# A change to a kernel

A Trainium2 kernel in Tile. Each change is traced through the code before it is run; then its result is given, and at the end why.

## The inputs

From the reference program:

~~~python
D_MODEL = 1024
BATCH = 1
SEQ = 256
DEPTH = 2
GRID_W = 64
CTX_LEN = 256
HEAD_DIM = 64
ROPE_BASE = 10000.0
EPS = 1e-6
NA_HEADS = 8
NA_WIN_ROWS = 8
NA_WIN_COLS = 16
NA_QCOLS = 16
NA_KCOLS = 32
NA_WIDTH = NA_HEADS * HEAD_DIM
SSM_HEADS = 16
SSM_HEADDIM = 64
SSM_D_INNER = SSM_HEADS * SSM_HEADDIM
SSM_STATE = 128
SSM_GROUPS = 2
SSM_CONV = 5
SSM_CONV_CH = SSM_D_INNER + 2 * SSM_GROUPS * SSM_STATE
SCAN_CHUNK = 128
SWA_HEADS = 8
SWA_KV_HEADS = 2
SWA_WINDOW = 128
SWA_BLOCK = 128
SWA_Q = SWA_HEADS * HEAD_DIM
SWA_KV = SWA_KV_HEADS * HEAD_DIM
RET_HEADS = 8
RET_QK_DIM = 64
RET_V_DIM = 128
RET_QK = RET_HEADS * RET_QK_DIM
RET_V = RET_HEADS * RET_V_DIM
EVEN_IN = 3 * NA_WIDTH + SSM_D_INNER + SSM_CONV_CH + 2 * SSM_HEADS
EVEN_OUT = NA_WIDTH + SSM_D_INNER
ODD_IN = SWA_Q + 2 * SWA_KV + 2 * RET_QK + 2 * RET_V
ODD_OUT = SWA_Q + RET_V
D_FF = 2816
N_EXPERTS = 8
TOP_K = 2
D_FF_EXPERT = 3584
kernel_name = "hybrid_diffusion_prefix_backbone"
~~~

The reference program's inputs, by name, type and shape:

~~~text
x: float32 [1, 256, 1024]
c: float32 [1, 1024]
ctx: float32 [1, 256, 1024]
c_ctx: float32 [1024]
ada_w: float32 [2, 1024, 6144]
ada_b: float32 [2, 6144]
norm_attn_g: float32 [2, 1024]
norm_ffn_g: float32 [2, 1024]
ev_w_in: float32 [1, 1024, 4128]
ev_w_out: float32 [1, 1536, 1024]
na_rpb: float32 [1, 8, 15, 31]
ssm_conv_w: float32 [1, 5, 1, 1536]
ssm_conv_b: float32 [1, 1536]
ssm_dt_bias: float32 [1, 2, 16]
ssm_a_log: float32 [1, 2, 16]
ssm_d: float32 [1, 16]
ssm_norm_g: float32 [1, 1024]
ffn_w1: float32 [1, 1024, 2816]
ffn_w3: float32 [1, 1024, 2816]
ffn_w2: float32 [1, 2816, 1024]
od_w_in: float32 [1, 1024, 3840]
od_w_out: float32 [1, 1536, 1024]
swa_sink: float32 [1, 8]
ret_log_decay: float32 [1, 2, 8]
ret_gn_g: float32 [1, 1024]
ret_gn_b: float32 [1, 1024]
moe_router: float32 [1, 1024, 8]
moe_w1: float32 [1, 8, 1024, 3584]
moe_w3: float32 [1, 8, 1024, 3584]
moe_w2: float32 [1, 8, 3584, 1024]
final_g: float32 [1024]
~~~

## The kernel

This version passes the check below. Parts that the changes do not touch are left out, as marked.

~~~python
import math
from contextlib import ExitStack
import numpy as np
import concourse.bass as bass
import concourse.tile as tile
from concourse import mybir
from concourse._compat import with_exitstack
F32 = mybir.dt.float32
F32R = mybir.dt.float32r
I32 = mybir.dt.int32
AF = mybir.ActivationFunctionType
ALU = mybir.AluOpType
AX = mybir.AxisListType
PSUM = bass.MemoryType.PSUM
P = 128
D = 1024
KD = 8
# ... lines 18 to 22 left out
def _const_tables():
# ... lines 24 to 27 left out
    row = (t // 64).astype(np.float32)
# ... lines 29 to 34 left out
    e8 = np.arange(8)
# ... lines 36 to 43 stand in the diff
        "cC": [("perm", p == (r // 64) * 64 + (r % 64 + 32) % 64), ("m0", np.where(p > r, NEG, 0.0).T),
# ... lines 45 to 61 left out
def _blocks(w):
    K, M = w.shape
    return w.reshape(K // P, P, M // P, P).transpose(2, 0, 1, 3).reshape(-1, P, P)
def _tiles(blocks):
    n = blocks.shape[0]
    assert n % 8 == 0
    return np.ascontiguousarray(blocks.reshape(n // 8, 8, P, P).transpose(0, 2, 1, 3)).reshape(n // 8, P, 1024)
def _cols(v):
    return v.reshape(-1, P).T
def prepare(x, c, ctx, c_ctx, ada_w, ada_b, norm_attn_g, norm_ffn_g,
# ... lines 72 to 75 left out
    cat = np.concatenate
    A = {}
# ... lines 78 to 105 left out
    A["f13"] = _tiles(_blocks(f))
    A["f2"] = _tiles(_blocks(ffn_w2[0]))
# ... lines 108 to 114 stand in the diff
    wq = wo[:512].reshape(2, 4, 64, D).transpose(1, 0, 2, 3).reshape(512, D)
    A["ods"] = _tiles(_blocks(wq))
# ... lines 117 to 120 left out
    c0 = np.clip(qc - 8, 0, 48)
# ... lines 122 to 133 left out
VOFF = {}
# ... lines 135 to 139 left out
@with_exitstack
# ... lines 141 to 158 stand in the diff
    nc.sync.dma_start(scc, A["cc"])
    for i in range(2):
# ... lines 161 to 168 stand in the diff
    def vc(n):
        o, w = VOFF[n]
        return vec[:, o:o + w]
    ident, ones = C("ident"), C("ones")
    def dump(name, ap):
        if dbg is not None and name in dbg:
            nc.gpsimd.dma_start(dbg[name], ap)
# ... lines 176 to 181 stand in the diff
        v = t[:, :n]
        if len(shape) == 2:
            v = v.rearrange("p (a b) -> p a b", a=shape[0])
        return v
    def pg(shape, name, dt=F32):
        return pool[0].tile(shape, dt, tag="pg", name=name, bufs=NPG)
    class Act:
        def __init__(self, n, name, dt=F32):
# ... lines 190 to 206 stand in the diff
            self.ap = ap
            self.tiles = {}
        def block(self, i):
# ... lines 210 to 213 left out
            hi, lo = self.tiles[t]
            return hi[:, j * P:(j + 1) * P], lo[:, j * P:(j + 1) * P]
    def mm3(o, wh, wl, xh, xl, first, last):
        T.matmul(o, wh, xh, start=first, stop=False)
        T.matmul(o, wh, xl, start=False, stop=False)
        T.matmul(o, wl, xh, start=False, stop=last)
# ... lines 220 to 227 stand in the diff
            T.matmul(pa[32 * c:32 * c + 32, :], scc[:, k, :], raw[:, part * 512:(part + 1) * 512],
# ... lines 229 to 235 stand in the diff
            T.transpose(pt[:, b * n:(b + 1) * n], sb[:n, b * P:(b + 1) * P], ident[:n, :n])
        o, _ = VOFF["adab%d" % l]
        for hi, half in enumerate(halves):
            for s in range(2):
                def view(ap):
                    return ap.rearrange("p (part half b) -> p half part b", part=2, half=2)[:, half]
                src = pt[:, 0:4 * n].rearrange("p (b half part t) -> p t half part b", b=4, half=len(halves),
                                               part=2)[:, s, hi]
# ... lines 244 to 251 left out
        pa = bank("ada")
# ... lines 253 to 271 left out
        while lg not in bgdone:
# ... lines 273 to 278 left out
        V.tensor_scalar(r, pst, scale, EPS, op0=ALU.mult, op1=ALU.add)
        G.tensor_tensor(r, r, mhalf[:, :n], op=ALU.pow)
        return r
    def diag_bcast(o, r, n):
        dg = hp([P, 4, P], "dg")
# ... lines 284 to 300 stand in the diff
    def norm_apply(l, w, s, k, pb, hf):
# ... lines 302 to 309 left out
    def norm_k(l, w, s, k, pb, hH, hL):
# ... lines 311 to 313 left out
        split(hH(k, *r), hL(k, *r), hf)
    def norm(l, w, s, hH, hL):
# ... lines 316 to 336 stand in the diff
                for s in range(2):
                    norm_k(0, 0, s, k, pbs[s], hH, hL)
        ws = Stream(A["evx"])
# ... lines 340 to 347 left out
        pps = [bank(), bank()]
# ... lines 349 to 353 left out
        def proj(m):
            pp = bank()
            proj_mm(ws, m, 8, hH, hL, pp, 0, 512)
            tick()
            return pp
        for m in range(2, 8):
            evac_q(m, proj(m))
        vt = xT[:, 0:4, :]
        for half in range(2):
# ... lines 363 to 377 left out
        pts = [xT[:, 4 + 2 * i:6 + 2 * i, :].rearrange("p a b -> p (a b)").rearrange("p (a b) -> p a b", a=4)
               for i in range(2)]
        def scores(o, t, rr, q0, k0, k1):
            q, k = (q0, q0 + P), (k0, k1)
            T.matmul(o, qH(t, *q)[rr], kH(t, *k)[rr], start=True, stop=False)
            T.matmul(o, qH(t, *q)[rr], kL(t, *k)[rr], start=False, stop=False)
            T.matmul(o, qL(t, *q)[rr], kH(t, *k)[rr], start=False, stop=True)
# ... lines 385 to 390 stand in the diff
                    bias = pool[0].tile([P, 2, 256], F32, tag="nab", name="nab", bufs=2)
                    nc.sync.dma_start(bias, A["nab"][h].rearrange("p (q k) -> p q k", q=2))
                    PT = pts[hh]
                    for qt in range(2):
                        sc = bank("ax")
                        scores(sc, t, rr, 256 + qt * P, 0, 512)
# ... lines 397 to 407 stand in the diff
                    sc = bank("ax")
                    for qt in range(2):
                        scores(sc[:, qt * 256:qt * 256 + 256], t, rr, qt * P, 0, 256)
# ... lines 411 to 447 stand in the diff
        S.activation(na, row[:, 0:32], AF.Exp)
        V.tensor_scalar(w1, u, 1.0, None, op0=ALU.add)
        S.activation(ln, w1, AF.Ln)
        V.reciprocal(rc, w1)
        V.tensor_scalar(w1, w1, 1.0, None, op0=ALU.subtract)
        V.tensor_tensor(u, u, w1, op=ALU.subtract)
        V.tensor_tensor(u, u, rc, op=ALU.mult)
        V.tensor_tensor(ln, ln, u, op=ALU.add)
        V.scalar_tensor_tensor(dt, x, 0.0, ln, op0=ALU.max, op1=ALU.add)
        V.scalar_tensor_tensor(av, dt, -1.0, na[:, None, :].to_broadcast([P, 4, 32]), op0=ALU.mult, op1=ALU.mult)
        pst = bank("ax")
        psv = pst[:, :384].rearrange("p (c k) -> p c k", c=4)
        for c in range(4):
# ... lines 461 to 467 stand in the diff
        V.tensor_copy(acj, psv[:, :, 0:32])
        pac = bank("ax")
        for d in range(2):
            for c in range(4):
                T.matmul(pac[32 * d:32 * d + 32, c * P:(c + 1) * P], av[:, c, :], C("tge" if d else "tle"),
                         start=True, stop=True)
# ... lines 474 to 493 stand in the diff
        for _ in na_it:
# ... lines 495 to 502 left out
        def hb(ap):
# ... lines 504 to 506 left out
        def conv_tail(m):
            if m >= 10:
                S.activation(CT[:, m - 10, :], cacc(m), AF.Silu, bias=cvb[:, m:m + 1])
# ... lines 510 to 516 stand in the diff
# ... lines 517 to 569 left out
                V.tensor_tensor(cbf[:, :, g, :], ptv, C("tle")[:, None, :].to_broadcast([P, 4, P]), op=ALU.mult)
                V.tensor_tensor(cbb[:, :, g, :], ptv, C("tge")[:, None, :].to_broadcast([P, 4, P]), op=ALU.mult)
# ... lines 572 to 622 left out
        for _ in s1:
# ... lines 624 to 627 left out
        for _ in s2:
# ... lines 629 to 639 left out
        for m in range(6):
            pp = bank()
# ... lines 642 to 655 stand in the diff
    def ffn0(hH, hL):
        ws = Stream(A["f13"])
# ... lines 658 to 675 left out
        ws = Stream(A["f2"])
        for m in range(7):
# ... lines 678 to 689 stand in the diff
    def layer1(hH, hL):
# ... lines 691 to 694 left out
        ws = Stream(A["odx"])
# ... lines 696 to 708 left out
        def evac_rk(m, pp):
            S.activation(rkT(m), pp, AF.Copy, scale=0.125)
            rope(rkT(m, 256), rkT(m, 256))
        pps = [bank(), bank()]
# ... lines 713 to 718 left out
        evac_rk(0, pps[1])
        def proj(m, a):
# ... lines 721 to 730 stand in the diff
            split(qH[:, m, :], qL[:, m, :], q[:, 1])
# ... lines 732 to 738 stand in the diff
                    k = kp * 2 + k2
                    cs = slice(k2 * 384, (k2 + 1) * 384)
# ... lines 741 to 745 left out
            for t in range(4):
# ... lines 747 to 749 left out
                else:
                    S.activation(rv[t][:, n * 384 - P:n * 384 + 256], pv[t][:, :384], AF.Copy)
        sH, sL = pg([P, 4, 256], "sH", F32R), pg([P, 4, 256], "sL", F32R)
# ... lines 753 to 762 stand in the diff
                        T.matmul(sc, qH[rr, t, q], kH[rr], start=True, stop=False)
                        T.matmul(sc, qH[rr, t, q], kL[rr], start=False, stop=False)
                        T.matmul(sc, qL[rr, t, q], kH[rr], start=False, stop=True)
                        mr = slice(384, 512) if qt == 0 else slice(256, 384)
                        V.tensor_tensor(sc[:, mr], sc[:, mr], C("m%d" % qt), op=ALU.add)
                        sm = sm_([5], "sm1")
# ... lines 769 to 789 stand in the diff
        lt = pg([P, 8, 64], "lt")
        def lgam(dst, src, n):
# ... lines 792 to 804 left out
        for d in range(2):
            for jt in range(2):
                S.activation(jd[:, d, jt, :], lg[:, d * 8:d * 8 + 8], AF.Exp,
                             scale=C("jb" if d else "jf")[:, jt:jt + 1])
        dec = [pg([P, 2, 2, 256], "dec") for _ in range(4)]
        def decay(h):
# ... lines 811 to 813 left out
            V.scalar_tensor_tensor(ef, C("rb"), lg[:, 8 + h:9 + h], ef, op0=ALU.mult, op1=ALU.add)
            S.activation(ef, ef, AF.Exp)
# ... lines 816 to 826 stand in the diff
            rq = hp([P, 256], "rqt")
            S.activation(rq, pp[:, 256:], AF.Copy)
# ... lines 829 to 832 left out
        for _ in sw:
            pass
        Q = []
        for d in range(2):
            qd = pg([P, 4, 256], "qd")
            for t in range(4):
                e = hp([P, 256], "qe")
                S.activation(e, C("im" if d else "ip1"), AF.Exp, scale=lgp[:, d * 4 + t:d * 4 + t + 1])
                G.tensor_tensor(qd[:, t, :], rqT[:, t, :], e, op=ALU.mult)
# ... lines 842 to 848 stand in the diff
        Hr = pg([P, 2, 512], "hr")
# ... lines 850 to 913 left out
        for _ in rt:
            pass
        wo = Stream(A["ods"])
        for m in range(8):
            pp = bank()[:, :256]
            for k in range(4):
                wh, wl = wo.block(m * 4 + k)
# ... lines 921 to 923 left out
        for m in range(8):
            pp = bank()[:, :256]
# ... lines 926 to 932 stand in the diff
        nc.sync.dma_start(held["cM"], A["cM"])
# ... lines 934 to 937 left out
        hTok = mp.tile([P, 2, 2, D], F32R, name="hTok", bufs=1)
# ... lines 939 to 966 left out
        V.tensor_tensor(sel, oh1, oh2, op=ALU.add)
# ... lines 968 to 977 left out
        V.tensor_tensor(mx[4], mx[2], mx[0], op=ALU.subtract)
        S.activation(mx[4], mx[4], AF.Exp)
        V.tensor_scalar(mx[5], mx[4], 1.0, None, op0=ALU.add)
        V.reciprocal(mx[5], mx[5])
        V.tensor_tensor(mx[4], mx[4], mx[5], op=ALU.mult)
        V.tensor_tensor(oh1, oh1, bc(mx[5]), op=ALU.mult)
        V.tensor_tensor(oh2, oh2, bc(mx[4]), op=ALU.mult)
        V.tensor_tensor(gate, oh1, oh2, op=ALU.add)
# ... lines 986 to 999 left out
        V.tensor_tensor(pm3, rows(key), colb(key), op=ALU.is_gt)
        V.tensor_tensor(pr3, rows(key), colb(key), op=ALU.is_equal)
        V.tensor_tensor(pr3, pr3, C("lt8").rearrange("p (a b) -> p a b", a=8), op=ALU.mult)
        V.tensor_tensor(pr3, pr3, pm3, op=ALU.add)
        V.tensor_reduce(rank, pr3, axis=AX.X, op=ALU.add)
        V.tensor_tensor(pm3, colb(iota8), rows(rank), op=ALU.is_equal)
# ... lines 1006 to 1023 left out
            oh = mp.tile([P, 2, 2, P], F32R, tag="oh", name="oh", bufs=2)
# ... lines 1025 to 1040 left out
        def xg128():
            xt = mp.tile([P, 2, KD, P], F32R, tag="xg", name="xg", bufs=4)
            return [xt[:, 0], xt[:, 1]]
# ... lines 1044 to 1059 stand in the diff
        fills = []
# ... lines 1061 to 1063 left out
        def prep(specs, blocks, later):
            oh, ohT = mk_oh(specs)
            for k in range(KD):
                if later:
                    fills.append(lambda k=k: gather_k(oh, blocks, k))
# ... lines 1069 to 1099 stand in the diff
                g = mp.tile([P, 512], F32, tag="g", name="g", bufs=2)
                if len(blk) == 2:
                    S.activation(g, hb[b][0], AF.Silu)
                    V.tensor_tensor(g, g, hb[b][1], op=ALU.mult)
                else:
                    g3 = mp.tile([64, 512], F32, tag="g3", name="g3", bufs=2)
                    S.copy(g[0:64], hb[b][0][64:128])
                    V.tensor_tensor(g[0:64], g[0:64], hb[b][0][0:64], op=ALU.add)
                    S.activation(g[0:64], g[0:64], AF.Silu)
# ... lines 1109 to 1123 stand in the diff
                    split(gh.rearrange("p a b -> p (a b)"), gl_.rearrange("p a b -> p (a b)"), pt)
                    gT.append([gh, gl_])
# ... lines 1126 to 1140 stand in the diff
            for half in range(2):
                yh = mp.tile([P, 512], F32R, tag="yh", name="yh", bufs=2)
                yl = mp.tile([P, 512], F32R, tag="yl", name="yl", bufs=2)
                yhv, ylv = (yh, yl) if len(src[half].shape) == 2 else (two(yh), two(yl))
                S.activation(yhv, src[half], AF.Copy, scale=gsl[:, gi:gi + 1])
                V.scalar_tensor_tensor(ylv, src[half], gsl[:, gi:gi + 1], yhv.bitcast(F32),
                                       op0=ALU.mult, op1=ALU.subtract)
                def comb(m, yh=yh, yl=yl, half=half):
                    pt = bank("ada")
                    for i in range(2):
                        ms = slice((2 * m + i) * P, (2 * m + i + 1) * P)
                        o = pt[:, i * 256:i * 256 + 256]
                        T.matmul(o, yh[:, ms], ohT, start=True, stop=False)
                        T.matmul(o, yl[:, ms], ohT, start=False, stop=True)
                    for i in range(2):
                        resid(1, 5, 4 * half + 2 * m + i, pt[:, i * 256:i * 256 + 256], 1)
                for m in range(2):
                    fills.append(lambda m=m, comb=comb: comb(m))
# ... lines 1159 to 1161 left out
        def w_of(p):
            if p == 0:
                return (lambda c, i: A["m13"][0, c, i]), (lambda c, i: A["m2"][0, c, i])
            return w_dyn(nc.values_load(idxi[0:1, p:p + 1], engines=(mybir.EngineType.SP,), min_val=0, max_val=7))
        def spec(p, base=0.0, gi=None, io=iota):
            return (io, col(slp, p), base, col(gtp, p), p if gi is None else gi)
        xs, ohTs = {}, {}
        xs[0], xs[2] = xg128(), xg128()
        ohTs[0], ohTs[2] = prep([spec(0), spec(2)], [xs[0], xs[2]], False)
        def prep_b():
# ... lines 1172 to 1241 stand in the diff
        V.tensor_copy(base, C("caps"))
        V.tensor_tensor(ov, cntp, base, op=ALU.is_gt)
# ... lines 1244 to 1250 left out
        with tc.For_i(0, nov, 1):
# ... lines 1252 to 1269 left out
            xf = xg128()
            ohF, = prep([(iota, lambda t: sm[:, 19, t:t + 1], sm[:, 20, 1:2], lambda t: sm[:, 19, 2 + t:3 + t], 9)],
                        [xf], False)
# ... lines 1273 to 1284 stand in the diff
            V.scalar_tensor_tensor(o, xT[:, k, 256:], vc("fin")[:, k:k + 1], pb, op0=ALU.mult, op1=ALU.mult)
            nc.sync.dma_start(out[:, k, :], o)
    with tc.tile_pool(name="pgp", bufs=1) as pgp:
# ... lines 1288 to 1290 left out
            h = ffn0(*h)
# ... lines 1292 to 1301 stand in the diff
def kernel(**inputs):
# ... lines 1303 to 1313 left out
~~~

## The check

Each version is built for the chip and then run in the instruction-level simulator with its race detector on. The run must end, and the outputs must be finite and agree with the reference within bounds. A version can fail by a data race, a semaphore race, a deadlock, NaN or inf, wrong values, a read of memory that it has not written, or a refusal by the build. The simulator fills memory that was never written with NaN and refuses most reads of bytes that still belong to an earlier tile. Tile gives a tile its slot at its first write; tiles of one tag take their slots in the order in which the code first writes them, while other ready work may be reordered; a deadlock over slots is found when the kernel is built.

## Change 1, to the kernel above

~~~diff
--- before.py
+++ after.py
@@ -36,8 +36,8 @@
     def row_(v):
         return np.broadcast_to(np.asarray(v)[None, :], (P, len(v)))
     groups = {
-        "ca": [("ident", p == r), ("ones", np.ones((P, P))), ("tle", p <= r), ("tge", p >= r),
-               ("ugt", p > r), ("ult", p < r)],
+        "ca": [("ident", p == r), ("ones", np.ones((P, P))), ("ult", p < r)],
+        "ct": [("tle", p <= r), ("tge", p >= r), ("ugt", p > r)],
         "cA": [("rf", np.maximum(i - j, 0).reshape(P, 512)), ("rb", np.maximum(j - i, 0).reshape(P, 512))],
         "cB": [("ip1", row_(t + 1)), ("im", row_(256 - t)), ("cos", np.concatenate([cos] * 4, axis=0)),
                ("sin", np.concatenate([-sin, sin, -sin, sin], axis=0))],
@@ -108,7 +108,7 @@
     w = od_w_in[0]
     q, k, v, rq, rk, rv, rg = np.split(w, np.cumsum([512, 128, 128, 512, 512, 1024])[:].tolist(), axis=1)
     q = q.reshape(D, 2, 4, 64).transpose(0, 2, 1, 3).reshape(D, 512)
-    A["odx"] = _tiles(_blocks(cat([k, rk, q, rq, rg], axis=1)))
+    A["odx"] = _tiles(_blocks(cat([k, rk[:, :P], q, rk[:, P:], rq, rg], axis=1)))
     vv = cat([v, rv], axis=1)
     A["odv"] = vv.reshape(4, 2, P, 3, 384).transpose(3, 0, 2, 1, 4).reshape(12, P, 768)
     wo = od_w_out[0]
@@ -141,18 +141,22 @@
 def tile_backbone(ctx: ExitStack, tc: tile.TileContext, A, out, upto=99, dbg=None):
     nc = tc.nc
     V, S, T, G = nc.vector, nc.scalar, nc.tensor, nc.gpsimd
-    NPG, NHP = 30, 6
+    NPG, NHP, NW = 30, 4, 6
     cp = ctx.enter_context(tc.tile_pool(name="cp", bufs=1))
-    ps = ctx.enter_context(tc.tile_pool(name="ps", bufs=1, space=PSUM))
+    c1_guard = tc.tile_pool(name="c1", bufs=1)
+    c1 = c1_guard.__enter__()
+    ps_guard = tc.tile_pool(name="ps", bufs=1, space=PSUM)
+    ps = [ps_guard.__enter__()]
     wp_guard = tc.tile_pool(name="wp", bufs=1)
     wp = wp_guard.__enter__()
-    NB = {"mm": 2, "ax": 4, "po": 1, "ada": 1}
+    NB = {"mm": 2, "ax": 2, "pt": 2, "po": 1, "ada": 1}
     def bank(tag="mm"):
-        return ps.tile([P, 512], F32, tag=tag, name="bk_" + tag, bufs=NB[tag])
+        return ps[0].tile([P, 512], F32, tag=tag, name="bk_" + tag, bufs=NB[tag])
     ca = cp.tile([P, A["ca"].shape[1]], F32, name="ca")
     vec = cp.tile([P, A["vec"].shape[1]], F32, name="vec")
-    row = cp.tile([P, A["row"].shape[1]], F32, name="row")
-    scc = cp.tile([P, KD, 32], F32, name="scc")
+    ct = c1.tile([P, A["ct"].shape[1]], F32, name="ct")
+    row = c1.tile([P, A["row"].shape[1]], F32, name="row")
+    scc = c1.tile([P, KD, 32], F32, name="scc")
     xT = cp.tile([P, KD, 512], F32, name="xT")
     mhalf = cp.tile([P, 16], F32, name="mhalf")
     G.memset(mhalf, -0.5)
@@ -161,8 +165,9 @@
         nc.scalar.dma_start(xT[:, 4 * i:4 * i + 4, :], A["xt"][:, 4 * i:4 * i + 4, :])
     nc.scalar.dma_start(ca, A["ca"])
     nc.scalar.dma_start(vec, A["vec"])
+    nc.scalar.dma_start(ct, A["ct"])
     nc.scalar.dma_start(row, A["row"][0].partition_broadcast(P))
-    held = {"ca": ca}
+    held = {"ca": ca, "ct": ct}
     def C(n):
         g, o, w = _CW[n]
         return held[g][:, o:o + w]
@@ -176,6 +181,8 @@
     pool = [None]
     def hp(shape, name, dt=F32):
         return pool[0].tile(shape, dt, tag="hp", name=name, bufs=NHP)
+    def pm_(shape):
+        return pool[0].tile(shape, F32, tag="Pm", name="Pm", bufs=2)
     def sm_(shape, name):
         t = pool[0].tile([P, 32], F32, tag="sm", name=name, bufs=8)
         n = int(np.prod(shape))
@@ -190,17 +197,17 @@
             self.pg = [pg([P, 2, 512], name, dt) for _ in range((n + 1) // 2)]
         def __call__(self, k, a=0, b=512):
             return self.pg[k // 2][:, k % 2, a:b]
-    def raw_tile():
-        return wp.tile([P, 1024], F32, tag="raw", name="raw", bufs=5)
+    def araw_tile(tag="araw"):
+        return wp.tile([P, 1024], F32, tag=tag, name="araw", bufs=2 if tag == "araw" else NW)
     def split(hi, lo, src):
         S.activation(hi, src, AF.Copy)
         V.tensor_tensor(lo, src, hi.bitcast(F32), op=ALU.subtract)
     def load_w(src, cols=1024):
-        raw = raw_tile()
-        nc.sync.dma_start(raw[:, :cols], src)
+        lo = wp.tile([P, 1024], F32R, tag="raw", name="raw", bufs=NW)
+        raw = lo.bitcast(F32)[:, :cols]
+        nc.sync.dma_start(lo[:, :cols], src.bitcast(F32R))
         hi = wp.tile([P, 1024], F32R, tag="whi", name="whi", bufs=3)
-        lo = wp.tile([P, 1024], F32R, tag="wlo", name="wlo", bufs=3)
-        split(hi[:, :cols], lo[:, :cols], raw[:, :cols])
+        split(hi[:, :cols], lo[:, :cols], raw)
         return hi, lo
     class Stream:
         def __init__(self, ap):
@@ -220,8 +227,8 @@
     mod = cp.tile([P, 2, 2, 48], F32, name="mod")
     gs = cp.tile([P, 2, 2, 2, 8], F32, name="gs")
     S.activation(scc, scc, AF.Silu)
-    def ada_tile(pa, l, g, k, half, pos):
-        raw = raw_tile()
+    def ada_tile(pa, l, g, k, half, pos, tag="araw"):
+        raw = araw_tile(tag)
         nc.sync.dma_start(raw, A["ada"][l, g, k, half])
         for part in range(2):
             c = pos + part
@@ -229,7 +236,7 @@
                      start=k == 0, stop=k == 7, tile_position=(0, 32 * c))
     def ada_evac(pa, l, g, halves):
         n = 64 * len(halves)
-        sb = hp([P, 512], "adas")
+        sb = pool[0].tile([P, 512], F32, tag="nab", name="adas", bufs=2)
         V.tensor_copy(sb[:n], pa[:n])
         pt = bank("ada")
         for b in range(4):
@@ -284,17 +291,21 @@
         V.tensor_tensor(dg[:, :n, :], ident[:, None, :].to_broadcast([P, n, P]),
                         r[:, :, None].to_broadcast([P, n, P]), op=ALU.mult)
         T.matmul(o, ones, dg[:, :n, :], start=True, stop=True)
+    sqs = {}
+    def norm_sq(s, k):
+        r = slice(s * 256, s * 256 + 256)
+        if k == 0:
+            sqs[s] = cp.tile([P, 256], F32, tag="sqa", name="sqa", bufs=2)
+            S.activation(sqs[s], xT[:, k, r], AF.Square)
+        else:
+            sq = hp([P, 256], "sq")
+            S.activation(sq, xT[:, k, r], AF.Square)
+            V.tensor_tensor(sqs[s], sqs[s], sq, op=ALU.add)
     def norm_stats(s):
         bk = bank("ax")
         pst = bk[:, 256:258]
-        sqs = []
-        for k in range(KD):
-            if k % 2 == 0:
-                sq = hp([P, 2, 256], "sq")
-            S.activation(sq[:, k % 2, :], xT[:, k, s * 256:s * 256 + 256], AF.Square)
-            for t in range(2):
-                T.matmul(pst[:, t:t + 1], sq[:, k % 2, t * P:(t + 1) * P], ones[:, 0:1], start=k == 0 and t == 0,
-                         stop=k == 7, skip_group_check=True)
+        for t in range(2):
+            T.matmul(pst[:, t:t + 1], sqs[s][:, t * P:(t + 1) * P], ones[:, 0:1], start=True, stop=True)
         r = rstd(pst, 2, 1.0 / D)
         diag_bcast(bk[:, 0:256], r, 2)
         return bk[:, 0:256]
@@ -316,21 +327,26 @@
         pb = norm_stats(s)
         for k in range(KD):
             norm_k(l, w, s, k, pb, hH, hL)
-    def resid(l, comp, m, src, s):
+    def resid(l, comp, m, src, s, sq=False):
         r = slice(s * 256, s * 256 + 256)
         V.scalar_tensor_tensor(xT[:, m, r], src, mcol(l, s, comp, m), xT[:, m, r], op0=ALU.mult, op1=ALU.add)
+        if sq:
+            norm_sq(s, m)
     def proj_mm(ws, m, K, xh, xl, pp, a, b, k0=0, k1=None, n=None):
         k1 = K if k1 is None else k1
         for k in range(k0, k1):
             wh, wl = ws.block(m * K + k)
             mm3(pp[:, a:b], wh, wl, xh(k, a, b), xl(k, a, b), k == 0, k == K - 1)
     def layer0():
+        for k in range(KD):
+            for s in range(2):
+                norm_sq(s, k)
         pbs = [norm_stats(s) for s in range(2)]
         hH, hL = Act(8, "hH", F32R), Act(8, "hL", F32R)
         for half in range(2):
             pa = bank("ada")
             for k in range(KD):
-                ada_tile(pa, 0, 0, k, half, 0)
+                ada_tile(pa, 0, 0, k, half, 0, "raw")
             ada_evac(pa, 0, 0, (half,))
             mk_gs(0, 0, "ga0", 4 * half, 4 * half + 4)
             for k in range(4 * half, 4 * half + 4):
@@ -385,6 +401,7 @@
         def nattn():
             for t in range(4):
                 po = bank("po")
+                ptcs = []
                 for hh in range(2):
                     h = 2 * t + hh
                     rr = slice(hh * 64, hh * 64 + 64)
@@ -397,11 +414,11 @@
                         V.tensor_tensor(sc[:, 256:], sc[:, 256:], bias[:, qt, :], op=ALU.add)
                         sm = sm_([4], "sm")
                         V.tensor_reduce(sm[:, 0:1], sc, axis=AX.X, op=ALU.max, negate=True)
-                        Pm = hp([P, 512], "Pm")
+                        Pm = pm_([P, 512])
                         S.activation(Pm, sc, AF.Exp, bias=sm[:, 0:1], accum_out=sm[:, 1:2])
                         V.reciprocal(sm[:, 2:3], sm[:, 1:2])
                         V.tensor_scalar(Pm, Pm, sm[:, 2:3], None, op0=ALU.mult)
-                        pt = bank("ax")
+                        pt = bank("pt")
                         for kt in range(4):
                             T.transpose(pt[:, kt * P:(kt + 1) * P], Pm[:, kt * P:(kt + 1) * P], ident)
                         S.copy(PT[:, :, qt * P:(qt + 1) * P], pt.rearrange("p (t k) -> p t k", t=4))
@@ -411,37 +428,39 @@
                     sm = sm_([3, 2], "smc")
                     V.tensor_reduce(sm[:, 0, :], sc.rearrange("p (q k) -> p q k", q=2), axis=AX.X, op=ALU.max,
                                     negate=True)
-                    Pm = hp([P, 2, 256], "Pmc")
+                    Pm = pm_([P, 2, 256])
                     for qt in range(2):
                         S.activation(Pm[:, qt, :], sc[:, qt * 256:qt * 256 + 256], AF.Exp, bias=sm[:, 0, qt:qt + 1],
                                      accum_out=sm[:, 1, qt:qt + 1])
                     V.reciprocal(sm[:, 2, :], sm[:, 1, :])
                     V.tensor_tensor(Pm, Pm, sm[:, 2, :, None].to_broadcast([P, 2, 256]), op=ALU.mult)
-                    pt = bank("ax")
+                    pt = bank("pt")
                     for qt in range(2):
                         for kt in range(2):
                             T.transpose(pt[:, (kt * 2 + qt) * P:(kt * 2 + qt + 1) * P],
                                         Pm[:, qt, kt * P:(kt + 1) * P], ident)
                     PTc = hp([P, 2, 256], "PTc")
                     S.copy(PTc, pt.rearrange("p (k q) -> p k q", k=2))
-                    for kt in range(4):
-                        T.matmul(po[rr, 256:512], vt[:, kt, h * 64:h * 64 + 64], PT[:, kt, :],
-                                 start=kt == 0, stop=kt == 3)
-                    for kt in range(2):
-                        T.matmul(po[rr, 0:256], vt[:, kt, h * 64:h * 64 + 64], PTc[:, kt, :], start=kt == 0,
-                                 stop=kt == 1)
+                    ptcs.append(PTc)
+                    if hh == 1:
+                        for c0, n, src in ((256, 4, pts), (0, 2, ptcs)):
+                            for kt in range(n):
+                                for i in range(2):
+                                    T.matmul(po[i * 64:i * 64 + 64, c0:c0 + 256],
+                                             vt[:, kt, (2 * t + i) * 64:(2 * t + i) * 64 + 64], src[i][:, kt, :],
+                                             start=kt == 0, stop=kt == n - 1)
                     yield
                 split(nH(t), nL(t), po)
         na_it = nattn()
         pp = proj(8)
         dtT = hp([P, 512], "dtT")
         S.activation(dtT, pp, AF.Identity, bias=vc("dtb"))
-        pt = bank("ax")
+        pt = bank("pt")
         for c in range(4):
             T.transpose(pt[:, c * P:(c + 1) * P], dtT[:, c * P:(c + 1) * P], ident)
         dtp = pg([P, 8, 4, 32], "dtp")
         x, u, w1, ln, rc, dt, av, wd = [dtp[:, i] for i in range(8)]
-        na = cp.tile([P, 32], F32, name="na")
+        na = c1.tile([P, 32], F32, name="na")
         V.tensor_copy(x, pt.rearrange("p (c k) -> p c k", c=4)[:, :, 0:32])
         S.activation(u, x, AF.Abs)
         S.activation(u, u, AF.Exp, scale=-1.0)
@@ -461,7 +480,7 @@
             for o, w, a, b in ((0, "tle", 0, 16), (16, "tge", 16, 32), (32, "ugt", 0, 16), (48, "ult", 16, 32),
                                (64, "ones", 0, 32)):
                 T.matmul(psv[:, c, o:o + b - a], C(w), av[:, c, a:b], start=True, stop=True)
-        ex = cp.tile([P, 4, 96], F32, name="ex")
+        ex = c1.tile([P, 4, 96], F32, name="ex")
         S.activation(ex, psv, AF.Exp)
         V.tensor_tensor(wd, ex[:, :, 32:64], dt, op=ALU.mult)
         acj = dtp[:, 0]
@@ -474,20 +493,19 @@
         acp = pg([P, 2, 512], "acp", F32R)
         acH, acL = acp[0:64, 0, :], acp[0:64, 1, :]
         split(acH, acL, pac[0:64, :])
-        idr = cp.tile([64, 64], F32R, name="idr")
+        idr = c1.tile([64, 64], F32R, name="idr")
         V.tensor_copy(idr, ident[0:64, 0:64])
         cacc = Act(12, "cacc")
         cvw, cvb = vc("cvw"), vc("cvb")
         for i, m in enumerate((8, 9, 10, 11, 0, 1, 2, 3, 4, 5, 6, 7)):
             pp = proj(9 + m)
-            xp = pg([P, 2, 260], "xp")
-            G.memset(xp[:, :, 0:2], 0.0)
-            G.memset(xp[:, :, 258:260], 0.0)
-            S.activation(xp[:, :, 2:258], pp.rearrange("p (s t) -> p s t", s=2), AF.Copy)
+            xp = pp.rearrange("p (s t) -> p s t", s=2)
             acc = cacc(m).rearrange("p (s t) -> p s t", s=2)
-            S.activation(acc, xp[:, :, 0:256], AF.Copy, scale=cvw[:, m * 5:m * 5 + 1])
-            for j in range(1, 5):
-                V.scalar_tensor_tensor(acc, xp[:, :, j:j + 256], cvw[:, m * 5 + j:m * 5 + j + 1], acc,
+            S.activation(acc, xp, AF.Copy, scale=cvw[:, m * 5 + 2:m * 5 + 3])
+            for d in (-2, -1, 1, 2):
+                a0, a1, b0 = max(0, -d), 256 - max(0, d), max(0, d)
+                V.scalar_tensor_tensor(acc[:, :, a0:a1], xp[:, :, b0:b0 + a1 - a0],
+                                       cvw[:, m * 5 + d + 2:m * 5 + d + 3], acc[:, :, a0:a1],
                                        op0=ALU.mult, op1=ALU.add)
             if i >= 1:
                 next(na_it, None)
@@ -510,7 +528,7 @@
                 return
             dst = BT[:, m - 8, :] if m >= 8 else cacc(m)
             S.activation(dst, cacc(m), AF.Silu, bias=cvb[:, m:m + 1])
-            pt = bank("ax")
+            pt = bank("pt")
             for c in range(4):
                 T.transpose(pt[:, c * P:(c + 1) * P], dst[:, c * P:(c + 1) * P], ident)
             for c in range(4):
@@ -642,14 +660,14 @@
             proj_mm(wo, m, 8, yH, yL, pp, 0, 512)
             tick()
             for s in range(2):
-                resid(0, 2, m, pp[:, s * 256:s * 256 + 256], s)
+                resid(0, 2, m, pp[:, s * 256:s * 256 + 256], s, True)
         need(0, 2)
         fH, fL = Act(8, "fH", F32R), Act(8, "fL", F32R)
         pps = [bank(), bank()]
         for s in range(2):
             for m in (6, 7):
                 proj_mm(wo, m, 8, yH, yL, pps[m - 6], s * 256, s * 256 + 256)
-                resid(0, 2, m, pps[m - 6][:, s * 256:s * 256 + 256], s)
+                resid(0, 2, m, pps[m - 6][:, s * 256:s * 256 + 256], s, True)
             norm(0, 1, s, fH, fL)
         dump("x1", xT)
         return fH, fL
@@ -678,12 +696,12 @@
             pp = bank()
             proj_mm(ws, m, NF, gH, gL, pp, 0, 512)
             for s in range(2):
-                resid(0, 5, m, pp[:, s * 256:s * 256 + 256], s)
+                resid(0, 5, m, pp[:, s * 256:s * 256 + 256], s, True)
         hH, hL = Act(8, "hH1", F32R), Act(8, "hL1", F32R)
         pp = bank()
         for s in range(2):
             proj_mm(ws, 7, NF, gH, gL, pp, s * 256, s * 256 + 256)
-            resid(0, 5, 7, pp[:, s * 256:s * 256 + 256], s)
+            resid(0, 5, 7, pp[:, s * 256:s * 256 + 256], s, True)
             norm(1, 0, s, hH, hL)
         dump("x2", xT)
         return hH, hL
@@ -721,10 +739,8 @@
             pp = bank()
             proj_mm(ws, m, 8, hH, hL, pp, a, 512)
             return pp
-        for m in range(1, 4):
-            evac_rk(m, proj(1 + m, 0))
         for m in range(4):
-            pp = proj(5 + m, 256)
+            pp = proj(2 + m, 256)
             q = hp([P, 2, 256], "qtmp")
             S.activation(q[:, 0], pp[:, 256:], AF.Copy, scale=0.125)
             rope(q[:, 1], q[:, 0])
@@ -732,7 +748,7 @@
         v1 = pg([P, 4, P], "v1")
         rv = [pg([P, 1024], "rv") for _ in range(4)]
         def vproj(n):
-            pv = [bank(), bank(), bank("ax"), bank("ax")]
+            pv = [bank(), bank(), bank("ada"), bank("ax")]
             for kp in range(4):
                 wh, wl = load_w(A["odv"][n * 4 + kp], 768)
                 for k2 in range(2):
@@ -753,10 +769,12 @@
         def swa():
             for t in range(4):
                 po = bank("po")
+                PTs = []
                 for kv in range(2):
                     h = t + 4 * kv
                     rr = slice(kv * 64, kv * 64 + 64)
                     PT = pg([P, 4, 256], "PT")
+                    PTs.append(PT)
                     for qt in range(2):
                         sc = bank("ax")
                         q = slice(qt * P, (qt + 1) * P)
@@ -769,21 +787,22 @@
                         V.tensor_reduce(sm[:, 0:1], sc, axis=AX.X, op=ALU.max)
                         snk = row[:, 48 + h:49 + h]
                         V.tensor_scalar(sm[:, 0:1], sm[:, 0:1], snk, -1.0, op0=ALU.max, op1=ALU.mult)
-                        Pm = hp([P, 512], "Pm")
+                        Pm = pm_([P, 512])
                         S.activation(Pm, sc, AF.Exp, bias=sm[:, 0:1], accum_out=sm[:, 1:2])
                         S.activation(sm[:, 2:3], snk, AF.Exp, bias=sm[:, 0:1])
                         V.tensor_tensor(sm[:, 3:4], sm[:, 1:2], sm[:, 2:3], op=ALU.add)
                         V.reciprocal(sm[:, 4:5], sm[:, 3:4])
                         V.tensor_scalar(Pm, Pm, sm[:, 4:5], None, op0=ALU.mult)
-                        pt = bank("ax")
+                        pt = bank("pt")
                         for kt in range(4):
                             T.transpose(pt[:, kt * P:(kt + 1) * P], Pm[:, kt * P:(kt + 1) * P], ident)
                         (V.tensor_copy if qt else S.copy)(PT[:, :, qt * P:(qt + 1) * P],
                                                           pt.rearrange("p (t k) -> p t k", t=4))
-                    for kt in range(4):
-                        T.matmul(po[rr, 0:256], v1[:, kt, kv * 64:kv * 64 + 64], PT[:, kt, :],
+                    yield
+                for kt in range(4):
+                    for i in range(2):
+                        T.matmul(po[i * 64:i * 64 + 64, 0:256], v1[:, kt, i * 64:i * 64 + 64], PTs[i][:, kt, :],
                                  start=kt == 0, stop=kt == 3)
-                    yield
                 split(sH[:, t, :], sL[:, t, :], po[:, 0:256])
         vproj(0)
         lt = sm_([1], "dummy")
@@ -816,11 +835,14 @@
             for jt in range(2):
                 V.tensor_tensor(e[:, jt, jt * P:(jt + 1) * P], e[:, jt, jt * P:(jt + 1) * P], ident, op=ALU.add)
         sw = swa()
+        for m in range(1, 4):
+            next(sw, None)
+            evac_rk(m, proj(5 + m, 0))
+        next(sw, None)
         vproj(1)
         next(sw, None)
         next(sw, None)
         vproj(2)
-        next(sw, None)
         next(sw, None)
         for m in range(4):
             pp = proj(9 + m, 256)
@@ -842,7 +864,7 @@
             Q.append(qd)
         kt_ = pg([P, 2, 512], "ktok")
         for jt in range(2):
-            pt = bank("ax")
+            pt = bank("pt")
             for t in range(4):
                 T.transpose(pt[:, t * P:(t + 1) * P], rkT(t, jt * P, (jt + 1) * P), ident)
             V.tensor_copy(kt_[:, jt, :], pt)
@@ -926,7 +948,7 @@
             for k in range(8):
                 wh, wl = wo.block(m * 8 + k)
                 mm3(pp, wh, wl, yH[k // 4][:, k % 4, :], yL[k // 4][:, k % 4, :], k == 0, k == 7)
-            resid(1, 2, m, pp, 1)
+            resid(1, 2, m, pp, 1, True)
         dump("x3", xT)
     def moe(mp):
         held["cM"] = mp.tile([P, A["cM"].shape[1]], F32, name="cM", bufs=1)
@@ -1044,16 +1066,20 @@
         def gather_k(oh, blocks, k):
             n = len(blocks)
             pt = bank("ada")
+            whole = blocks[0][0].dtype == F32
             for part in range(2):
-                o = pt[:, part * 256:part * 256 + n * P]
+                o = pt[:, 0:n * P] if whole else pt[:, part * 256:part * 256 + n * P]
                 for t in range(2):
-                    T.matmul(o, hTok[:, part, t, k * P:(k + 1) * P], oh[:, t, 0:n, :], start=t == 0, stop=t == 1)
+                    T.matmul(o, hTok[:, part, t, k * P:(k + 1) * P], oh[:, t, 0:n, :],
+                             start=t == 0 and not (whole and part == 1), stop=t == 1 and (part == 1 or not whole))
             for j, b in enumerate(blocks):
                 hsrc = pt[:, j * P:(j + 1) * P]
                 lsrc = pt[:, 256 + j * P:256 + (j + 1) * P]
                 if len(b) == 2:
                     S.activation(b[0][:, k, :], hsrc, AF.Copy)
                     V.tensor_copy(b[1][:, k, :], lsrc)
+                elif b[0].dtype == F32:
+                    S.activation(b[0][:, k, :], hsrc[:, 0:64], AF.Copy)
                 else:
                     S.activation(b[0][:, k, 0:64], hsrc[:, 0:64], AF.Copy)
                     V.tensor_copy(b[0][:, k, 64:128], lsrc[:, 0:64])
@@ -1069,31 +1095,46 @@
                 else:
                     gather_k(oh, blocks, k)
             return ohT
-        def load2(src):
-            raw = mp.tile([P, 2048], F32, tag="mraw", name="mraw", bufs=NRAW)
-            nc.sync.dma_start(raw, src)
-            hi = mp.tile([P, 2048], F32R, tag="mhi", name="mhi", bufs=3)
-            lo = mp.tile([P, 2048], F32R, tag="mlo", name="mlo", bufs=3)
-            split(hi, lo, raw)
-            return hi, lo
-        def mmb(o, b, sl, wh, wl, first, last):
-            if len(b) == 2:
+        def load2(src, whole):
+            raw = mp.tile([P, 2048], F32R, tag="mraw", name="mraw", bufs=NRAW)
+            rawf = raw.bitcast(F32)
+            nc.sync.dma_start(raw, src.bitcast(F32R))
+            if whole:
+                return rawf, None
+            hi = mp.tile([P, 2048], F32R, tag="mhi", name="mhi", bufs=NHI)
+            split(hi, raw, rawf)
+            return hi, raw
+        plan, ready = [], []
+        def next_w():
+            while plan and len(ready) <= AHEAD:
+                ready.append(plan.pop(0)())
+            return ready.pop(0)
+        def mmb(o, b, sl, wh, wl, first, last, k, K):
+            if b[0].dtype == F32:
+                c = 64 * (k % 2)
+                T.matmul(o[c:c + 64], sl(b[0]), wh, start=k < 2, stop=k >= K - 2,
+                         tile_position=(0, c))
+            elif len(b) == 2:
                 T.matmul(o, sl(b[0]), wh, start=first, stop=False)
                 T.matmul(o, sl(b[0]), wl, start=False, stop=False)
                 T.matmul(o, sl(b[1]), wh, start=False, stop=last)
             else:
                 T.matmul(o, sl(b[0]), wh, start=first, stop=False)
                 T.matmul(o, sl(b[0]), wl, start=False, stop=last)
-        def stage_a(w13, c, blocks):
+        def stage_a(blocks, mid=None):
+            whole = blocks[0][0].dtype == F32
             hb = [[bank("ax"), bank("ax")] for _ in blocks]
             for i in range(2):
                 for q in range(2):
-                    wh, wl = load2(w13(c, i * 2 + q))
+                    wh, wl = next_w()
                     for k4 in range(4):
                         k = q * 4 + k4
                         cs = slice(k4 * 512, k4 * 512 + 512)
                         for b, blk in enumerate(blocks):
-                            mmb(hb[b][i], blk, lambda x: x[:, k, :], wh[:, cs], wl[:, cs], k == 0, k == 7)
+                            mmb(hb[b][i], blk, lambda x: x[:, k, :], wh[:, cs], None if whole else wl[:, cs],
+                                k == 0, k == 7, k, 8)
+                    if mid and i == 0 and q == 1:
+                        mid()
                     fill()
             gl = []
             for b, blk in enumerate(blocks):
@@ -1109,15 +1150,20 @@
                     S.copy(g3, hb[b][1][64:128])
                     V.tensor_tensor(g3, g3, hb[b][1][0:64], op=ALU.add)
                     V.tensor_tensor(g[0:64], g[0:64], g3, op=ALU.mult)
-                gl.append((g, len(blk)))
+                gl.append((g, 0 if whole else len(blk)))
             return gl
-        def stage_b(w2, c, gl, accs, first, last):
+        def stage_t(gl):
             gT = []
             for g, kind in gl:
                 n = P if kind == 2 else 64
                 pt = bank("po")
                 for i in range(4):
                     T.transpose(pt[:, i * n:(i + 1) * n], g[:n, i * P:(i + 1) * P], ident[:n, :n])
+                if kind == 0:
+                    gf = mp.tile([P, 4, 64], F32, tag="gh", name="gf", bufs=2)
+                    V.tensor_copy(gf, pt[:, 0:256].rearrange("p (a b) -> p a b", a=4))
+                    gT.append([gf])
+                    continue
                 gh = mp.tile([P, 4, P], F32R, tag="gh", name="gh", bufs=2)
                 if kind == 2:
                     gl_ = mp.tile([P, 4, P], F32R, tag="gl", name="gl", bufs=2)
@@ -1126,15 +1172,26 @@
                 else:
                     split(gh[:, :, 0:64], gh[:, :, 64:128], pt[:, 0:256].rearrange("p (a b) -> p a b", a=4))
                     gT.append([gh])
+            return gT
+        def stage_b(gT, accs, first, last):
+            whole = gT[0][0].dtype == F32
             for q in range(2):
-                wh, wl = load2(w2(c, q))
+                wh, wl = next_w()
+                if whole:
+                    for half in range(2):
+                        for q2 in range(2):
+                            f = q * 2 + q2
+                            hs = slice(q2 * 1024 + half * 512, q2 * 1024 + half * 512 + 512)
+                            T.matmul(accs[0][half][64 * q2:64 * q2 + 64], gT[0][0][:, f, :], wh[:, hs],
+                                     start=first and q == 0, stop=last and q == 1, tile_position=(0, 64 * q2))
+                    continue
                 for q2 in range(2):
                     f = q * 2 + q2
                     for b, blk in enumerate(gT):
                         for half in range(2):
                             hs = slice(q2 * 1024 + half * 512, q2 * 1024 + half * 512 + 512)
                             mmb(accs[b][half], blk, lambda x: x[:, f, :], wh[:, hs], wl[:, hs],
-                                first and f == 0, last and f == 3)
+                                first and f == 0, last and f == 3, 0, 0)
         def two(ap):
             return ap.rearrange("p (a b) -> p a b", a=2)
         def finish(src, gi, ohT):
@@ -1172,70 +1229,74 @@
             xs[3], xs[1] = xg128(), xg128()
             ohTs[3], ohTs[1] = prep([spec(3), spec(1)], [xs[3], xs[1]], True)
         def prep_c(a):
-            t = xg128()
-            xs[a], xs[a + 1] = [t[0]], [t[1]]
+            t = mp.tile([P, 2, KD, 64], F32, tag="xf", name="xf", bufs=2)
+            xs[a], xs[a + 1] = [t[:, 0]], [t[:, 1]]
             ohTs[a], ohTs[a + 1] = prep([spec(a, io=iotd), spec(a + 1, io=iotd)], [xs[a], xs[a + 1]], True)
         xs1b = mp.tile([P, KD, P], F32R, name="xs1b", bufs=1)
         def prep_d():
             xs[8] = [xs1b]
             ohTs[8], = prep([spec(1, 128.0, 8, iotd)], [xs[8]], True)
         ysp = [[xT[:, 4 * b + 2 * h:4 * b + 2 * h + 2, 0:256] for h in range(2)] for b in range(2)]
-        pend = []
-        def flush():
-            if pend:
-                pend.pop(0)()
-        sp_n = [0]
-        sp_w = []
-        def special():
-            n = sp_n[0]
-            sp_n[0] += 1
-            if not sp_w:
-                sp_w.extend(w_of(1))
-            gl = stage_a(sp_w[0], n, [xs[1], xs[8]])
-            flush()
-            def b_sp():
-                for b in range(2):
-                    accs = [bank("ax"), bank("ax")]
-                    acc2.append(accs)
-                stage_b(sp_w[1], n, gl, acc2, True, True)
-                for b in range(2):
-                    for half in range(2):
-                        if n == 0:
-                            V.tensor_copy(ysp[b][half], two(acc2[b][half]))
-                        else:
-                            V.tensor_tensor(ysp[b][half], ysp[b][half], two(acc2[b][half]), op=ALU.add)
-                if n == 6:
-                    finish(ysp[0], 1, ohTs[1])
-                    finish(ysp[1], 8, ohTs[8])
-            acc2 = []
-            pend.append(b_sp)
+        jobs = []
         job = 0
         for p in (0, 2, 3, 4, 5, 6, 7):
-            w13, w2 = w_of(p)
-            accs = []
-            def b_main(c, gl, p=p, w2=w2, accs=accs):
-                if c == 0:
-                    accs.append([bank(), bank()])
-                stage_b(w2, c, gl, accs, c == 0, c == 6)
-                if c == 6:
-                    finish(accs[0], p, ohTs[p])
             for c in range(7):
-                if p == 0 and c == 1:
-                    prep_b()
-                if p == 2 and c == 1:
-                    prep_c(4)
-                if p == 2 and c == 3:
-                    prep_d()
-                if p == 3 and c == 1:
-                    prep_c(6)
-                gl = stage_a(w13, c, [xs[p]])
-                flush()
-                pend.append(lambda c=c, gl=gl, f=b_main: f(c, gl))
+                jobs.append((p, c))
                 if p >= 4:
                     if job in (1, 5, 9, 13, 17, 20, 23):
-                        special()
+                        jobs.append((1, sum(j[0] == 1 for j in jobs)))
                     job += 1
-        flush()
+        ws = {}
+        def w_get(p):
+            if p not in ws:
+                ws[p] = w_of(p)
+            return ws[p]
+        for n in range(len(jobs) + 1):
+            if n < len(jobs):
+                for i in range(4):
+                    plan.append(lambda p=jobs[n][0], c=jobs[n][1], i=i: load2(w_get(p)[0](c, i), p >= 4))
+            if n:
+                for q in range(2):
+                    plan.append(lambda p=jobs[n - 1][0], c=jobs[n - 1][1], q=q: load2(w_get(p)[1](c, q), p >= 4))
+        main = {}
+        def stage_2(p, c, gT):
+            if p != 1:
+                if c == 0:
+                    main[p] = [[bank(), bank()]]
+                stage_b(gT, main[p], c == 0, c == 6)
+                if c == 6:
+                    finish(main[p][0], p, ohTs[p])
+                return
+            acc = [[bank("ax"), bank("ax")] for _ in range(2)]
+            stage_b(gT, acc, True, True)
+            for b in range(2):
+                for half in range(2):
+                    if c == 0:
+                        V.tensor_copy(ysp[b][half], two(acc[b][half]))
+                    else:
+                        V.tensor_tensor(ysp[b][half], ysp[b][half], two(acc[b][half]), op=ALU.add)
+            if c == 6:
+                finish(ysp[0], 1, ohTs[1])
+                finish(ysp[1], 8, ohTs[8])
+        prev = None
+        gT = []
+        for p, c in jobs:
+            if (p, c) == (0, 1):
+                prep_b()
+            if (p, c) == (2, 1):
+                prep_c(4)
+            if (p, c) == (2, 3):
+                prep_d()
+            if (p, c) == (3, 1):
+                prep_c(6)
+            def mid():
+                if prev is not None:
+                    gT.append(stage_t(prev[1]))
+            gl = stage_a([xs[1], xs[8]] if p == 1 else [xs[p]], mid)
+            if prev is not None:
+                stage_2(*prev[0], gT.pop())
+            prev = ((p, c), gl)
+        stage_2(*prev[0], stage_t(prev[1]))
         while fills:
             fill()
         ov, base = sm[:, 15, 0:8], sm[:, 16, 8:16]
@@ -1273,12 +1334,15 @@
             accs = [[bank(), bank()]]
             w13, w2 = w_dyn(r)
             for c in range(7):
-                gl = stage_a(w13, c, [xf])
-                stage_b(w2, c, gl, accs, c == 0, c == 6)
+                for src in [w13(c, i) for i in range(4)] + [w2(c, q) for q in range(2)]:
+                    plan.append(lambda src=src: load2(src, False))
+                stage_b(stage_t(stage_a([xf])), accs, c == 0, c == 6)
             finish(accs[0], 9, ohF)
             while fills:
                 fill()
         dump("x4", xT)
+        for k in range(KD):
+            norm_sq(1, k)
         pb = norm_stats(1)
         for k in range(KD):
             o = hp([P, 256], "fo")
@@ -1292,10 +1356,14 @@
         if upto >= 3:
             layer1(*h)
     wp_guard.__exit__(None, None, None)
-    NHP, NRAW = 4, 4
+    ps_guard.__exit__(None, None, None)
+    c1_guard.__exit__(None, None, None)
+    NHP, NRAW, NHI, AHEAD = 4, 6, 3, 1
     if upto >= 4:
-        with tc.tile_pool(name="mp", bufs=1, reuse_waits="tile") as mp:
-            pool[0] = mp
+        with tc.tile_pool(name="mp", bufs=1, reuse_waits="tile") as mp, \
+                tc.tile_pool(name="mps", bufs=1, space=PSUM, reuse_waits="tile") as mps:
+            NB.update({"ax": 4, "pt": 0})
+            pool[0], ps[0] = mp, mps
             moe(mp)
     else:
         nc.sync.dma_start(out, xT[:, :, 256:512])
~~~

### Trace

1. Inventory, in diff order.
- Tables: "tle", "tge", "ugt" move to "ct"; "ult" stays in "ca". odx columns become k, rk[:128], q, rk[128:], rq, rg.
- Pools: new c1 (ct, row, scc, later na, ex, idr). ps becomes closable. Banks are mm 2, ax 2, pt 2, po 1, ada 1. NHP is 4, tag Pm has 2, tag raw has NW=6, tag araw has 2.
- load_w: the DMA lands in an F32R tile, which then becomes lo in place.
- Norms: squares are accumulated by norm_sq in tag sqa.
- nattn and swa: the PV matmuls of two heads interleave by partition half.
- Conv: reads PSUM directly, without padding.
- vproj: banks mm, mm, ada, ax. The rk projections move between swa steps.
- MoE: a whole-fp32 path, a plan/ready weight queue, and the jobs list. The PSUM pool is reopened with ax 4.

2. PSUM count. The first phase is 2+2+2+1+1 = 8 banks. After `NB.update({"ax": 4, "pt": 0})` it is 2+4+1+1 = 8. Every printed `bank("pt")` lies in layer0 or layer1, and moe uses "ax", "po", "ada" and mm. The exits run wp, ps, c1, the reverse of entry. Whether a hidden SSM line holds more than two "ax" banks is not visible.

3. load_w. Is `nc.sync.dma_start(lo[:, :cols], src.bitcast(F32R))` legal? The Trainium skill's DMA page ties a casting DMA to GpSimd and remarks that a float32r destination counts as a cast, because a float32r source is read as float32. Here both operands carry F32R by name, so no conversion is written. The remark taken literally would refuse the sync queue; the printed lines do not show how the builder compares the two types. This stays an open risk of refusal, and load2 shares it. The rest is sound: `split(hi, lo, raw)` reads raw into hi on ScalarE, then VectorE writes lo over the same addresses from raw minus hi. Both views belong to one tile, so Tile orders load, copy and subtract.

4. Workspace: raw 6×4 KiB + whi 3×4 + araw 2×4 = 44 KiB, against 5×4 + 3×4 + 3×4 = 44 before. hp loses two 2 KiB slots and Pm gains two.

5. norm_sq. First layer0 trip: k=0, s=0 creates sqs[0], s=1 creates sqs[1]; k=1..7 add. The residual calls run m=0..5 for both halves, then 6 and 7, so m=0 renews each accumulator first; ffn0 does 0..6 then 7. The printed layer1 call is s=1 only, and moe rebuilds `norm_sq(1, k)` before its last norm_stats. The two pst columns each use start=True. Clearing written bits for column 1 leaves column 0's data, and nothing more accumulates there.

6. nattn. For c0=256, kt runs 0..3, with i=0 writing po[0:64] and i=1 writing po[64:128]. Can the second start clear the first group? The Trainium skill's PSUM page limits the clear to the quadrants written, 0–1 and 2–3 here, so the open groups are independent. The c0=0 groups start only after the c0=256 groups stop. PTc of hh=0 stays live across one yield and occupies one of four hp slots, leaving three; hp uses on the left-out lines cannot be counted. swa has the same split, and both PTs are written before its matmuls.

7. Conv. The original is sum w[j]·x[t+j−2]. For d=−2: a0=2, a1=256, b0=0, length 254. For d=2: a0=0, a1=254, b0=2, length 254. The d=0 activation writes all 256 columns first, so each tap adds into written bytes and zero padding is unnecessary. Each VectorE tap has one PSUM tensor input, xp, and one SBUF input, acc.

8. odx. Block 0 is k, 1 is rk0, 2..5 are q (`proj(2 + m, 256)`), 6..8 are rk1..3 (`proj(5 + m, 0)`, m=1..3), and rq remains at 9. The rk blocks are produced before the kt_ transposes read rkT. v1 is filled by vproj(0) before the first PV. swa yields eight times, and after the printed drain the final split is finished.

9. vproj takes "ada". Would a background ada accumulation still hold it? The printed layer1 proj has no tick, but the lines that finish the background work are left out.

10. MoE queue. Plan for n=0: four w13 of (0,0). For n=1: four w13 of (0,1), then two w2 of (0,0). Consumption in the loop is stage_a(n), four tiles, then stage_2(n−1), two tiles; the same order holds for a special job and for the final lone two. next_w fills ready to two and pops one, so one tile beyond the current exists, within mhi 3 and mraw 6. The overflow loop appends six per c and consumes six, so nothing crosses the loop edge.

11. Whole path. `p >= 4` in load2 matches the F32 blocks of prep_c; job 1 uses F32R blocks. In stage_a, k=0 starts partitions 0–63 and k=1 starts 64–127; k=6 and 7 stop them. The printed half-to-half addition forms the sum. In stage_b, f=0 and 2 fill the lower half and f=1 and 3 the upper; the duplicated iotd indices feed both halves to finish. gather_k opens once at part 0, t 0 and closes at part 1, t 1, which sums hi and lo in PSUM over 256 columns.

12. MoE slots. A special job uses four ax for hb; these are read into g before its acc takes four. stage_t drains the old g tiles in mid, before new ones are written. mm accumulators of p are read by finish at c=6 before (p',0) takes new ones. Weight buffers total 48+24 KiB plus 8 for xf, against 32+24+24.

13. Reuse of c1. The printed moe reads "lt8" and "caps" from cM; "ident", "ones" and "ult" remain in cp. No printed moe line reads row or ct.

14. Weighing. No certain value, slot or ordering fault appears. The riskiest new access is the F32R weight DMA on sync; the line bearing on it is `src.bitcast(F32R)`, which makes the two named dtypes equal, though the DMA remark keeps a refusal possible and would rank first. The forecast is a pass, with build refusal as the main alternative.

Verdict before the run: it passes the check (chance of passing: 64 in 100).

### Result

The version was refused by the build.

~~~text
ValueError: only gpsimd can initiate dmas that cast (dtypes that differ, or float32r to float32r), but attempted to cast in_=AP(tensor=DRamTensorHandle(name='in_evx', shape=VecI64([29, 128, 1024]), dtype=dt.float32r, base_partition=0, manual_sbuf_range=None, manual_base_name=None, donated_from=None), offset=0, ap=[[1024, 128], [1, 1024]], const_val=None, runtime_checks=(), dep_tracking_offset=None) to out=AP(tensor=Tile(name='raw_354', shape=VecI64([128, 1024]), dtype=dt.float32r, base_partition=0, manual_sbuf_range=None, manual_base_name=None, donated_from=None), offset=0, ap=[[1024, 128], [1, 1024]], const_val=None, runtime_checks=(), dep_tracking_offset=None)
  line 367, in layer0: proj_mm(ws, m, 8, hH, hL, pps[m], 0, 512, k0, k0 + 4)
  line 338, in proj_mm: wh, wl = ws.block(m * K + k)
  line 220, in block: self.tiles[t] = load_w(self.ap[t])
  line 208, in load_w: nc.sync.dma_start(lo[:, :cols], src.bitcast(F32R))
~~~

## Trying a fix

Step 3 named this refusal as an open risk: `in_evx` and tile `raw_354` both carry float32r at line 208 of `load_w`, on the sync queue. Both sides of the transfer need a float32 view, with the shared tile kept; `load2` has the same slip.

~~~diff
--- before.py
+++ after.py
@@ -206,5 +206,5 @@
         lo = wp.tile([P, 1024], F32R, tag="raw", name="raw", bufs=NW)
         raw = lo.bitcast(F32)[:, :cols]
-        nc.sync.dma_start(lo[:, :cols], src.bitcast(F32R))
+        nc.sync.dma_start(raw, src)
         hi = wp.tile([P, 1024], F32R, tag="whi", name="whi", bufs=3)
         split(hi[:, :cols], lo[:, :cols], raw)
@@ -1099,5 +1099,5 @@
             raw = mp.tile([P, 2048], F32R, tag="mraw", name="mraw", bufs=NRAW)
             rawf = raw.bitcast(F32)
-            nc.sync.dma_start(raw, src.bitcast(F32R))
+            nc.sync.dma_start(rawf, src)
             if whole:
                 return rawf, None
~~~

Both weight loads become plain float32 copies into float32 views of the same tiles, so neither meets the casting rule. No slot or byte is added, and the in-place subtraction still writes the float32r view. The refusal came in the first layer, so later phases have not been built: space totals, slots on left-out lines, and any use of the closed `c1` tiles in the MoE are the remaining risks. A pass is more likely than not. Chance of passing: 77 in 100.

The patched version was refused by the build.

~~~text
DOES NOT COMPILE: [INTERNAL_ERROR] [NCC_INLA001] Unhandled exception with message: === BIR verification failed ===
Reason: Instruction output is consumed by FP32r matmult I-361 but is not rounded to FP32r
Instruction: I-355
Opcode: DMACopy
Instruction Source: (DMACopy: I-355)Source Kernel "kernel:"File "kernel.py",line 208
Output index: 0
Argument AP:
Access Pattern: [[1024,128],[1,1024]]
Offset: 0
Memory Location: {raw_354}@SB<0,51520>(128x4096)#Internal DebugInfo: <raw_354||[128, 1024]>
[cut]
~~~

### A second try, on top of the first

The queue refusal of change 1 is gone, and the plain copy fell short. The verifier names DMACopy I-355, line 208, whose output `raw_354` is consumed by FP32r matmult I-361 without rounding; the message is cut after that. Change 1 lets the load and the low part share one tile in `load_w`. VectorE overwrites the bytes with F32R before the matmul, but the verifier still counts the DMA as a writer of that location. A rounding DMA would not serve, since `src - hi` needs the full float32 values. A repair has to give the low part its own F32R tile, written only by `split`, within the same space. `load2` has the same sharing.

~~~diff
--- before.py
+++ after.py
@@ -142,5 +142,5 @@
     nc = tc.nc
     V, S, T, G = nc.vector, nc.scalar, nc.tensor, nc.gpsimd
-    NPG, NHP, NW = 30, 4, 6
+    NPG, NHP, NW = 30, 4, 3
     cp = ctx.enter_context(tc.tile_pool(name="cp", bufs=1))
     c1_guard = tc.tile_pool(name="c1", bufs=1)
@@ -204,9 +204,9 @@
         V.tensor_tensor(lo, src, hi.bitcast(F32), op=ALU.subtract)
     def load_w(src, cols=1024):
-        lo = wp.tile([P, 1024], F32R, tag="raw", name="raw", bufs=NW)
-        raw = lo.bitcast(F32)[:, :cols]
-        nc.sync.dma_start(raw, src)
+        raw = wp.tile([P, 1024], F32, tag="raw", name="raw", bufs=NW)
+        nc.sync.dma_start(raw[:, :cols], src)
+        lo = wp.tile([P, 1024], F32R, tag="wlo", name="wlo", bufs=3)
         hi = wp.tile([P, 1024], F32R, tag="whi", name="whi", bufs=3)
-        split(hi[:, :cols], lo[:, :cols], raw)
+        split(hi[:, :cols], lo[:, :cols], raw[:, :cols])
         return hi, lo
     class Stream:
@@ -1097,12 +1097,12 @@
             return ohT
         def load2(src, whole):
-            raw = mp.tile([P, 2048], F32R, tag="mraw", name="mraw", bufs=NRAW)
-            rawf = raw.bitcast(F32)
-            nc.sync.dma_start(rawf, src)
+            raw = mp.tile([P, 2048], F32, tag="mraw", name="mraw", bufs=NRAW)
+            nc.sync.dma_start(raw, src)
             if whole:
-                return rawf, None
+                return raw, None
             hi = mp.tile([P, 2048], F32R, tag="mhi", name="mhi", bufs=NHI)
-            split(hi, raw, rawf)
-            return hi, raw
+            lo = mp.tile([P, 2048], F32R, tag="mlo", name="mlo", bufs=NHI)
+            split(hi, lo, raw)
+            return hi, lo
         plan, ready = [], []
         def next_w():
@@ -1359,5 +1359,5 @@
     ps_guard.__exit__(None, None, None)
     c1_guard.__exit__(None, None, None)
-    NHP, NRAW, NHI, AHEAD = 4, 6, 3, 1
+    NHP, NRAW, NHI, AHEAD = 4, 5, 2, 1
     if upto >= 4:
         with tc.tile_pool(name="mp", bufs=1, reuse_waits="tile") as mp, \
~~~

Every F32R weight tile is now written only by `split`, so the verifier has no unrounded writer there. Space stays equal: `wp` holds 12+12+12+8 = 44 KiB, and the MoE weights 40+16+16 = 72 KiB. With `AHEAD` 1 at most two weight tiles are live, which two `mhi` and two `mlo` slots just cover. The build got as far as verification, so slot deadlocks looked absent; tighter slots, values and races remain as risks. Chance of passing: 80 in 100.

The patched version passed the check.

The run confirms that separate float32 landing tiles and F32R low parts pass; the patched version was not run on a chip. The patch cures the fault for the build. It gives up the in-place low part and slots: `NW` 6 to 3, `NRAW` 6 to 5, `NHI` 3 to 2. No run tested `load2` or these counts alone. "with the shared tile kept" was false: the second refusal excludes a float32 copy there.

## Why change 1 failed

The rule that decides the first refusal is the Trainium skill's DMA page: a float32r source is read as float32, so a float32r destination always casts, and a cast during a DMA belongs to GpSimd. Equal dtype names do not lift it.

The second refusal has its own rule. A DMA from a kernel input into a tile that an FP32r matmul consumes must write it as FP32r, and the build's verifier holds this against the DMA that writes the tile as float32, even though VectorE overwrites those bytes before the matmul. In the shared tile the two rules meet: an F32R destination is a cast that sync may not issue, and a float32 view leaves an unrounded writer behind `wl`.

Before the change neither rule was broken. In `load_w`, `raw` was an F32 tile loaded by a plain copy and read by `split` alone, and `hi` and `lo` were F32R tiles that only `split` wrote.

On a chip. The build refuses this version, so no program exists and nothing reaches a chip.

The trace in hindsight. Step 3 reached the deciding line and the deciding page statement, but kept the refusal only as a risk. It wrote that "both operands carry F32R by name, so no conversion is written", and left the rest to how the builder compares types. The page's wording already covers equal names, and the same page says that the split of features between the queues is enforced at build time. The `nc.sync` issue and the F32R tile stood in the printed lines, so the refusal followed. Step 14 then repeated that `src.bitcast(F32R)` "makes the two named dtypes equal" and forecast a pass.

Step 3 also called the in-place low part sound because Tile orders load, copy and subtract. That order holds, but it does not answer the verifier, which objects to the dtype of a writer and not to its order. The second refusal shows that rule.

Step 4's workspace sum for the failing version, 44 KiB, is right, and the patched version keeps that total. Step 12 sets "48+24 KiB plus 8 for xf" against "32+24+24"; both are 80, and the patched version again holds 72 KiB of weight buffers beside `xf`.

To carry over. When a change lands a DMA in a float32r tile, check the issuing queue first: bitcasting the source to float32r does not avoid the cast rule, so on sync or scalar both sides should stay float32. On those queues, land data from a kernel input in a float32 tile of its own, because a DMA that writes it through a float32 view of a tile that an FP32r matmul reads is refused as unrounded.
